# A change to a kernel

A Trainium2 kernel in raw Bass. Each change is traced through the code before it is run; then its result is given, and at the end why.

## The inputs

From the reference program:

~~~python
D_MODEL = 1024
BATCH = 1
SEQ = 512
DEPTH = 1
MIX_WIDTH = D_MODEL
MLSTM_WIDTH = MIX_WIDTH // 2
ATTN_WIDTH = MIX_WIDTH - MLSTM_WIDTH
MLSTM_HEADS = 4
MLSTM_HEAD_DIM = MLSTM_WIDTH // MLSTM_HEADS
MLSTM_QKV_BLOCK = 4
MLSTM_CONV = 5
MLSTM_CHUNK = 64
ATTN_HEAD_DIM = 64
ATTN_HEADS = ATTN_WIDTH // ATTN_HEAD_DIM
DILATED_PATTERNS = ((128, 1), (512, 4), (2048, 16))
ATTN_BLOCK = 64
REL_BUCKETS = 32
REL_MAX_DIST = 1024
N_EXPERTS = 16
EC_CAPACITY_FACTOR = 2
D_FF_EXPERT = 2 * D_MODEL
NORM_EPS = 1e-6
N_MOD = 6
PROJ_WIDTHS = (MLSTM_WIDTH, MLSTM_WIDTH, MLSTM_HEADS, MLSTM_HEADS, MLSTM_HEADS, MLSTM_HEADS,
               ATTN_WIDTH, ATTN_WIDTH, ATTN_WIDTH)
PROJ_TOTAL = sum(PROJ_WIDTHS)
DEPTH_2 = 2
N_META = 16
CHUNK = 128
PAD = (-N_META) % CHUNK
RET_HEADS = 4
RET_DK = 48
RET_DV = 96
RET_QK = RET_HEADS * RET_DK
RET_W = RET_HEADS * RET_DV
POOL_WINDOWS = (2, 4, 8, 16)
POOL_GROUP = 64
POOL_W = len(POOL_WINDOWS) * POOL_GROUP
FOX_HEADS = 6
FOX_DH = 64
def setup_inputs(seed=0):
    out = dict(first_inputs(seed))
    for name, value in second_inputs(seed + 1).items():
        if name != "x":
            out[name + "_2"] = value
    return out
def setup_inputs(seed=0):
    import zlib
    import numpy as np
    out = dict(_drawn_inputs(seed))
    spreads = {}
    factors = {'b_ada': 2.781,
     'norm1_g': 7.167,
     'conv_b': 5.921,
     'b_igate': 8.0,
     'mlstm_norm_g': 8.0,
     'mlstm_skip': 8.0,
     'q_norm_g': 8.0,
     'k_norm_g': 8.0,
     'rel_bias': 4.047,
     'norm2_g': 7.776,
     'b_router': 8.0,
     'ln_emb_g_2': 5.21,
     'ln_emb_b_2': 5.007,
     'ret_gn_g_2': 8.0,
     'ln1_g_2': 3.84,
     'ln1_b_2': 3.758,
     'ln2_g_2': 4.111,
     'ln2_b_2': 3.891}
    for name, (base, spread) in spreads.items():
        noise = np.random.default_rng([zlib.crc32(name.encode()), seed]).standard_normal(out[name].shape)
        drawn = base * np.exp(spread * noise) if base else spread * noise
        out[name] = jnp.asarray(drawn.astype(out[name].dtype))
    for name, factor in factors.items():
        out[name] = (out[name] * factor).astype(out[name].dtype)
    return out
~~~

## The kernel

This version passes the check below. Parts that the changes do not touch are left out, as marked.

~~~python
import math
from contextlib import ExitStack
import numpy as np
import concourse.bass as bass
from concourse import mybir
F32 = mybir.dt.float32
FR = mybir.dt.float32r
ALU = mybir.AluOpType
ACT = mybir.ActivationFunctionType
AX_X = mybir.AxisListType.X
P = 128
S = 512
D = 1024
KC = D // P
TT = S // P
SLOT = 4096
NSLOT = 6
MH, MD = 4, 128
GATE_AT, GATE_W = (0, 64), 104
AH, AD = 8, 64
TAPS = 5
NE, CAP, DFE = 16, 64, 2048
EPS1 = 1e-6
ROW_ADA, ROW_N1, ROW_C, ROW_N2, ROW_CW, ROW_CB, ROW_MG, ROW_SK, ROW_QG, ROW_KG = 0, 48, 56, 64, 72, 92, 96, 100, 104, 105
FIRST = 64
ROWS_A = 106
# ... lines 27 to 29 left out
ARENA = 24800
# ... lines 31 to 57 left out
    def count(self, stage, i=None):
        return self.start + (self.first[stage] + (self.size[stage] if i is None else i + 1))
# ... lines 60 to 64 left out
    def take(self, eng, banks, filled, stage, i):
        n = self.first[stage] + i
        eng.wait_ge(filled, self.start + (n + 1))
        return banks[(n + (self.start if self.base else 0)) % len(banks)]
def program(nc, a, out):
    with ExitStack() as ctx:
        def sb(name, shape):
            return ctx.enter_context(nc.sbuf_tensor(name, shape, F32))
        def sem(name):
            return ctx.enter_context(nc.semaphore(name))
        vpsum = ctx.enter_context(nc.psum_tensor("vpsum", [P, 4, 512], F32))
        apsum = ctx.enter_context(nc.psum_tensor("apsum", [P, 4, 512], F32))
        vbank = [vpsum[:, i, :] for i in range(4)]
        abank = [apsum[:, i, :] for i in range(4)]
        with ExitStack() as names:
            ring = names.enter_context(nc.sbuf_tensor("ring", [P, NSLOT, SLOT], F32))
            arena = names.enter_context(nc.sbuf_tensor("arena", [P, ARENA], F32))
# ... lines 82 to 84 left out
        with ExitStack() as names:
            names.enter_context(nc.sbuf_tensor("ring_room", [P, NSLOT, SLOT], F32))
# ... lines 87 to 93 left out
        def region(start, n, pattern, **kw):
            return arena[:, start:start + n].rearrange(pattern, **kw)
        R0 = 0
# ... lines 97 to 111 left out
        bias = region(R3 + 6144, 2 * 2 * 896, "p (a e x) -> p a e x", a=2, e=2)
# ... lines 113 to 132 left out
        def share(start, n, pattern=None, rows=P, **kw):
            part = shared[0:rows, start:start + n]
            return part.rearrange(pattern, **kw) if pattern else part
# ... lines 136 to 142 left out
        wrout = share(1888, KC * NE, "p (c e) -> p c e", e=NE)
# ... lines 144 to 146 left out
        rotm, tri = share(1840, P), share(1968, P)
        metar = sb("metar", [P, P])
        rms1 = arena[:, 23312:23824]
        negM = arena[0:40, 23824:24336]
        ident = sb("ident", [P, P])
        ones = sb("ones", [P, P])
        colsA = sb("colsA", [P, ROWS_A])
        colsB = sb("colsB", [P, ROWS_B])
        cs = sb("cs", [P, KC])
        inv32 = sb("inv32", [P, 1])
        eps1 = sb("eps1", [P, 1])
        mod = sb("mod", [P, 48])
# ... lines 159 to 161 left out
        bmask = sb("bmask", [P, 32])
        qg8 = sb("qg8", [P, 1])
# ... lines 164 to 169 stand in the diff
        bvec = arena[0:AH, R3 + 6144 + 0:R3 + 6144 + DIFFS]
        bval = sb("bval", [33, AH])
# ... lines 172 to 185 left out
        MOD_ROW_AT = {0: 11, 3: 8, 4: 9, 6: 10}
        MOD_PREV = {11: 7, 8: 11, 9: 8, 10: 9}
# ... lines 188 to 201 stand in the diff
        silu_c, cs_ready, sq_done, h_done, x_stored = sem("silu_c"), sem("cs_ready"), sem("sq_done"), sem("h_done"), sem("x_stored")
        conv_done, xc_done, wbd_done = sem("conv_done"), sem("xc_done"), sem("wbd_done")
# ... lines 204 to 210 left out
        factor_done, factor_cut, weight_done = sem("factor_done"), sem("factor_cut"), sem("weight_done")
# ... lines 212 to 218 stand in the diff
        w_ada = a["w_ada"][0].rearrange("(c p) n -> p c n", p=P)
# ... lines 220 to 222 left out
        def row_used(i):
            return v_filled, V.count(f"modrow{i}")
        q_used, k_used, v_used = (v_filled, V.count("aqT")), (v_filled, V.count("akT")), (a_filled, A.count(f"av{TT - 1}"))
        xm_used, o_used = (v_filled, V.count("xm")), (a_filled, A.count("sigo"))
# ... lines 227 to 245 left out
        def mod_buffer(i):
            return modr[:, i % 2, :] if i < 4 else rms1[:, :]
        x2 = region(4096, KC * S, "p (c t) -> p c t", c=KC)
# ... lines 249 to 255 stand in the diff
        work = arena[0:NE, M0 + 512:M0 + 1024]
        picked = arena[0:NE, M0 + 1024:M0 + 1536]
        rank = arena[0:NE, M0 + 1536:M0 + 2048]
        top8 = arena[0:NE, M0 + 2048:M0 + 2056]
        sel = region(M0 + 2560, TT * 2 * CAP, "p (t a c) -> p t a c", t=TT, a=2)
        selg = region(M0 + 3072, TT * 2 * CAP, "p (t a c) -> p t a c", t=TT, a=2)
        selT_r = arena_r[:, M0 + 3584:M0 + 3584 + S]
        xin = region(M0 + 4096, KC * CAP, "p (c n) -> p c n", c=KC)
        sg = region(M0 + 4608, 2 * 512, "p (g f) -> p g f", g=2)
        hid = region(M0 + 5632, 2 * 512, "p (g f) -> p g f", g=2)
        hidT = region(M0 + 6656, 2 * 512, "p (g j n) -> p g j n", g=2, j=4)
        ye_hi, ye_lo = arena_r[:, M0 + 7680:M0 + 7680 + D], arena_r[:, M0 + 4608:M0 + 4608 + D]
        slot_gate = sb("slot_gate", [P, 1])
        slots_iota = region(M0 + 8704, TT * 2 * CAP, "p (t a c) -> p t a c", t=TT, a=2)
        assert M0 + 9216 <= ARENA
        brout = sb("brout", [1, NE])
        g2s = sb("g2s", [P, KC])
        rst = sb("rst", [P, 3, TT])
# ... lines 274 to 280 stand in the diff
        down_done = sem("down_done")
        hT_done = sem("hT_done")
        gather_done = sem("gather_done")
# ... lines 284 to 287 left out
        xin_copied = sem("xin_copied")
# ... lines 289 to 293 left out
        acc_done = sem("acc_done")
        x3_done = sem("x3_done")
        G_BANK, U_BANK = (vbank[0], vbank[1]), (vbank[2], vbank[3])
        Y_BANK = (vbank[0], vbank[1])
        HT_BANK = (abank[0], abank[1])
        XIN_BANK, SELT_BANK = abank[2], abank[3]
# ... lines 300 to 417 left out
        tok_mean, tok_std, tok_rstd, warmed = sem("tok_mean"), sem("tok_std"), sem("tok_rstd"), sem("warmed")
# ... lines 419 to 425 stand in the diff
        fo_filled, fo_freed = sem("fo_filled"), sem("fo_freed")
# ... lines 427 to 433 stand in the diff
        def turns_before(l, u):
# ... lines 435 to 441 left out
        def _(sp):
# ... lines 443 to 447 left out
            for j in range(6):
                if j == 1:
                    sp.wait_ge(ym_done, MH)
                    sp.dma_start(arena[:, 8192:12288], x_d).then_inc(xre_in, 16)
                sp.wait_ge(v_filled, (V.count("modrow11"), V.count("mix"), V.count("mix", 3), V.count("mix", 3), V.count("mix"), V.count("mix"))[j])
# ... lines 453 to 467 left out
            def layer_unit(l, n):
                slot, at = unit_slot(l, n), 0
                if l == 0 and n < NSLOT2:
                    if n < 2:
                        sp.wait_ge(gu_done, 8 * NE)
                    else:
                        sp.wait_ge(down_done, 2 * NE - (n == 2))
# ... lines 475 to 478 left out
                rows = unit_rows(n)
# ... lines 480 to 494 left out
        def _(pool):
# ... lines 496 to 569 left out
            pool.wait_ge(v_freed, V.count(f"logits{TT - 1}"))
# ... lines 571 to 573 left out
            pool.wait_ge(v_freed, V.count(f"logits{2 * TT - 1}"))
# ... lines 575 to 579 left out
            for u in range(MH * TT):
                jt = u % TT
                for d, way in ((0, 1), (1, -1)):
                    if jt < TT - 1:
                        pool.wait_ge(factor_done, 2 * ((TT - 1) * (u // TT) + jt) + d + 1)
                    else:
                        pool.wait_ge(a_freed, A.count(f"rows{u // TT}", d))
                    diagonal = E[:, u % 2, d, jt * P:jt * P + P]
                    pool.affine_select(out=diagonal, in_=diagonal, compare_op=ALU.is_ge, fill=0.0, base=0,
                                       pattern=[[way, P]], channel_multiplier=-way).then_inc(factor_cut, 1)
# ... lines 590 to 595 stand in the diff
            for l in range(LAYERS):
                pool.dma_start(bfb[:, l, :], a["b_f_2"][l].rearrange("(o h) -> o h", o=1).broadcast_to([P, FH])).then_inc(meta_in, 16)
            pool.wait_ge(v_freed, V.count("rankE"))
            pool.wait_ge(a_freed, A.count("h2tok"))
# ... lines 600 to 609 left out
            pool.wait_ge(acc_done, 8 * NE + 1)
# ... lines 611 to 615 left out
            def link(ins):
                steps[0] += 1
                ins.then_inc(pool_step, 1)
                pool.wait_ge(pool_step, steps[0])
            for l in range(LAYERS):
# ... lines 621 to 628 left out
                pool.wait_ge(a_filled, ALl.count("ro3"))
# ... lines 630 to 663 left out
        def _(act):
# ... lines 665 to 674 left out
            def take(stage, i=0):
                return A.take(act, abank, a_filled, stage, i)
# ... lines 677 to 723 left out
            def square_qk(c):
                act.wait_ge(v_freed, V.count("aqT" if c < 4 else "akT", c % 4))
                if c >= 4:
                    act.wait_ge(qk_scaled, c - 3)
                act.activation(asq[:, c % 4, :], (aq if c < 4 else ak)[:, c % 4, :], ACT.Square).then_inc(asq_done, 1)
            def root_qk(c):
                act.activation(asq[:, c % 4, :], take(f"ss{c}")[:, :], ACT.Sqrt, bias=eps1[:, 0:1], scale=1.0 / AD).then_inc(a_freed, 1)
# ... lines 731 to 733 left out
            for t in range(TT):
                act.activation(av[:, t, :], take(f"av{t}")[:, :], ACT.Copy).then_inc(a_freed, 1)
# ... lines 736 to 744 left out
            act.activation(gates[0:40, 4, :], gates[0:40, 4, :], ACT.Exp, scale=-1.0).then_inc(expm_done, 1)
            for u in range(AU + 1):
                if u >= 1:
                    act.wait_ge(inverted, u)
                    for e in range(2):
                        x = weight[:, (u - 1) % 3, e, :]
                        act.activation(x, x, ACT.Copy, scale=ast[:, 2 * ((u - 1) % 2) + e, 3:4]).then_inc(prob_done, 1)
                if u < AU:
                    for e in range(2):
                        act.wait_ge(v_freed, V.count(f"logits{u}", e))
                        x, at = weight[:, u % 3, e, :], 2 * (u % 2) + e
                        act.activation(x, x, ACT.Exp, bias=ast[:, at, 0:1], scale=-1.0, accum_out=ast[:, at, 2:3]).then_inc(exp_done, 1)
# ... lines 757 to 762 left out
            for c in range(2 * MH):
# ... lines 764 to 769 stand in the diff
                for jt in range(TT):
                    u = h * TT + jt
                    for d in range(2):
                        b = take(f"rows{h}", d)
                        if u >= 2 and d == 0:
                            act.wait_ge(weight_done, u - 1)
                        elif u >= 2:
                            act.wait_ge(v_freed, V.count(f"score{(u - 2) // TT}", (u - 2) % TT))
# ... lines 778 to 780 left out
                        act.activation(E[:, u % 2, d, diag], b[:, diag], ACT.Relu, scale=-1.0,
                                       bias=gneg[:, jt, r:r + 1]).then_inc(act_step, 1)
                        rest = slice(jt * P + P, hi) if d == 0 else slice(0, jt * P)
                        if rest.start < rest.stop:
                            act.activation(E[:, u % 2, d, rest], b[:, rest], ACT.Exp, bias=gcol[:, jt, r:r + 1]).then_inc(act_step, 1)
# ... lines 786 to 788 left out
                        act.activation(E[:, u % 2, d, diag], E[:, u % 2, d, diag], ACT.Exp, scale=-1.0)\
                           .then_inc(factor_done if jt < TT - 1 else a_freed, 1)
            for h in range(MH):
                for t in range(TT):
                    act.wait_ge(v_freed, V.count(f"hout{h}", 2 * t + 1))
# ... lines 794 to 796 left out
                    act.activation(rms1[:, n % 4 * P:n % 4 * P + P], htok[:, t, h * P:h * P + P], ACT.Square,
                                   accum_out=hst[:, 0, 4 * h + t:4 * h + t + 1]).then_inc(hsq_done, 1)
            act.wait_ge(hsq_done, MH * TT)
            act.activation(hst[:, 1, :], hst[:, 0, :], ACT.Sqrt, bias=eps1[:, 0:1], scale=1.0 / MD).then_inc(hrms_done, 1)
# ... lines 801 to 831 stand in the diff
                    act.activation(sg[:, g, :], G_BANK[g][:, :], ACT.Silu).then_inc(silu_done, 1)
                    if g == 0:
                        act.wait_ge(selT_done, e + 1)
                        act.activation(selT_r.bitcast(FR), SELT_BANK[:, :], ACT.Copy).then_inc(selT_copied, 1)
                        act.wait_ge(gate_summed, e + 1)
                        act.activation(slot_gate[:], XIN_BANK[:, 0:1], ACT.Copy).then_inc(gate_copied, 1)
# ... lines 838 to 844 stand in the diff
                    act.activation(ye_hi[:, 512 * i:512 * i + 512].bitcast(FR), Y_BANK[i][:, :], ACT.Copy, scale=slot_gate[:, 0:1]).then_inc(ye_high, 1)
            def warm_root(n):
                act.activation(warm, eps2[:], ACT.Sqrt).then_inc(warmed, 1)
# ... lines 848 to 851 left out
            def norm(plan, k, n, bias, high=None, whole=False, between=None):
                w, t = (S, TT) if whole else (L2, 5)
                for part, stage in ((mu, f"sum{k}"), (rstd, f"sq{k}")):
                    b = plan.take(act, apair, a_filled, stage, 0)
                    act.activation(cols(part, whole), bank(b, whole), ACT.Copy).then_inc(a_freed, 1)
                act.wait_ge(a_freed, plan.count(f"tok{k}"))
                act.activation(tokst[:, 4, 0:t], tokst[:, 3, 0:t], ACT.Sqrt, bias=eps2[:, 0:1], scale=1.0).then_inc(tok_std, 1)
                for part, stage in ((mu, f"mean{k}"), (rstd, f"rstd{k}")):
                    b = plan.take(act, apair, a_filled, stage, 0)
                    act.activation(part[:, 0:w], flat(b)[:, 0:w], ACT.Copy).then_inc(a_freed, 1)
                for c in range(KC):
                    act.wait_ge(scaled, KC * n + c + 1)
                    dst = H[:, c, 0:w] if high is None else high[:, c, 0:w].bitcast(FR)
                    act.activation(dst, H[:, c, 0:w], ACT.Identity, bias=bias[:, c:c + 1], scale=1.0).then_inc(normed, 1)
                    if c == 2 and between is not None:
                        between()
            def weights_high(l, n):
# ... lines 869 to 871 left out
                act.activation(unit_part(l, n, True).bitcast(FR), unit_part(l, n, False, wring), ACT.Copy).then_inc(w_high, 1)
# ... lines 873 to 883 left out
                def take(stage, i=0):
                    return ALl.take(act, apair, a_filled, stage, i)
# ... lines 886 to 1007 left out
        def _(dve):
            steps = [0]
            def link(ins):
                steps[0] += 1
                ins.then_inc(dve_step, 1)
                dve.wait_ge(dve_step, steps[0])
            def take(stage, i=0):
                return V.take(dve, vbank, v_filled, stage, i)
# ... lines 1016 to 1028 left out
            dve.tensor_copy(colsA[:, 0:FIRST], take("colsA")[:, 0:FIRST]).then_inc(v_freed, 1)
# ... lines 1030 to 1094 left out
            for q, way in ((0, 1), (32, -1)):
                rows = slice(q, q + 8)
                Bc = gates[rows, 4, ::way]
                link(dve.tensor_tensor_scan(Bc, gates[rows, 2, ::way], gates[rows, 1, ::way], 0.0, ALU.mult, ALU.add))
            for q, way in ((0, 1), (32, -1)):
                rows = slice(q, q + 8)
# ... lines 1101 to 1161 left out
            for u in range(AU + 2):
                if 1 <= u <= AU:
                    inverse(u - 1)
                if u < AU:
# ... lines 1166 to 1168 left out
                    for e in range(2):
                        if u >= 3:
                            dve.wait_ge(turn_full[e], u - 2)
                        dve.tensor_tensor_reduce(out=weight[:, u % 3, e, :], in0=take(f"logits{u}", e)[:, :], in1=bias[:, pr % 2, e, P * qt:P * qt + S],
                                                 scale=1.0, scalar=3e38, op0=ALU.add, op1=ALU.min,
# ... lines 1174 to 1199 left out
            for h in range(MH):
                if h + 1 < MH:
                    weighted(h + 1)
                for t in range(TT):
# ... lines 1204 to 1213 left out
                    dve.wait_ge(v_freed, V.count(f"hout{h}", 2 * t))
                    dve.scalar_tensor_tensor(hn, vpsum[:, k + 1, 0:MD], den[:, 1, 1:2], hn, ALU.mult, ALU.add).then_inc(v_freed, 1)
                    dve.wait_ge(v_freed, V.count(f"hout{h}", 2 * t + 1))
            dve.wait_ge(hrms_done, 1)
            link(dve.reciprocal(hst[:, 2, :], hst[:, 1, :]))
# ... lines 1219 to 1225 left out
            for h in range(MH):
                link(dve.tensor_scalar(xc[h], xc[h], colsA[:, ROW_SK + h:ROW_SK + h + 1], None, ALU.mult))
                b = take("ymT", h)
                dve.scalar_tensor_tensor(yT[:, h, :], b[:, :], colsA[:, ROW_MG + h:ROW_MG + h + 1], xc[h],
                                         ALU.mult, ALU.add).then_inc(v_freed, 1)
                dve.wait_ge(v_freed, V.count("ymT", h))
                dve.tensor_tensor(yT[:, h, :], yT[:, h, :], sigo[:, h, :], ALU.mult).then_inc(ym_done, 1)
# ... lines 1233 to 1253 stand in the diff
            dve.wait_ge(rexp_done, 1)
            link(dve.reduce_sum(rst[:, 1, :], rlog[:], AX_X))
            link(dve.reciprocal(rst[:, 2, :], rst[:, 1, :]))
            dve.tensor_tensor(affT[:, :, 0:NE], rlog[:], by_token(rst[:, 2, :], NE), ALU.mult).then_inc(aff_done, 1)
            dve.tensor_copy(aff, take("affE")[0:NE, :]).then_inc(v_freed, 1)
            dve.wait_ge(v_freed, V.count("affE"))
# ... lines 1260 to 1273 stand in the diff
                    return x.rearrange("p t a c -> p t (a c)")
                dve.tensor_tensor(flat(sel), flat(slots_iota), rankT[:, :, bass.ds(e, 1)].broadcast_to([P, TT, 2 * CAP]),
                                  ALU.is_equal).then_inc(sel_done, 1)
# ... lines 1277 to 1283 stand in the diff
                    dve.wait_ge(silu_done, 2 * e + g + 1)
                    dve.tensor_tensor(hid[:, g, :], sg[:, g, :], U_BANK[g][:, :], ALU.mult).then_inc(hid_done, 1)
# ... lines 1286 to 1291 stand in the diff
                                             ALU.mult, ALU.subtract).then_inc(ye_low, 1)
                for c in range(KC):
                    dve.wait_ge(scatter_done, 8 * e + c + 1)
                    dve.tensor_tensor(acc[:, c, :], acc[:, c, :], OUT_BANK[c % 4][:, :], ALU.add).then_inc(acc_done, 1)
            dve.wait_ge(acc_done, 8 * NE + 1)
            steps2 = [0]
            def link2(ins):
                steps2[0] += 1
                ins.then_inc(dve2, 1)
                dve.wait_ge(dve2, steps2[0])
            def norm(plan, k, src, gain, n, bias=None, whole=False):
                w, t = (S, TT) if whole else (L2, 5)
                def center(c):
                    dve.tensor_tensor(src[:, c, 0:w], src[:, c, 0:w], mu[:, 0:w], ALU.add).then_inc(centered, 1)
                def scale(c):
                    dve.wait_ge(centered, KC * n + c + 1)
                    dve.scalar_tensor_tensor(H[:, c, 0:w], src[:, c, 0:w], gain[:, c:c + 1], rstd[:, 0:w], ALU.mult, ALU.mult).then_inc(scaled, 1)
                def stream_low(c):
                    dve.wait_ge(normed, KC * n + c + 1)
                    dve.scalar_tensor_tensor(h_lo[:, c, 0:w].bitcast(FR), H[:, c, 0:w], bias[:, c:c + 1], h_hi[:, c, 0:w],
                                             ALU.add, ALU.subtract).then_inc(h_low, 1)
                b = plan.take(dve, apair, a_filled, f"tok{k}", 0)[:, 0, :]
                minus, second, square, var, std = (tokst[:, i, 0:t] for i in range(5))
                dve.tensor_scalar(minus, b[:, 0:t], -1.0 / D, None, ALU.mult).then_inc(tok_mean, 1)
# ... lines 1316 to 1321 left out
                dve.reciprocal(second, std).then_inc(tok_rstd, 1)
# ... lines 1323 to 1352 left out
            for l in range(LAYERS):
                VLl, ALl = VL.layer(l), AL.layer(l)
                def take(stage, i=0):
                    return VLl.take(dve, vpair, v_filled, stage, i)
# ... lines 1357 to 1367 left out
                for j in range(4):
# ... lines 1369 to 1374 left out
                    if j < 2:
                        for s in range(2):
                            rows = slice(64 * s, 64 * s + 64)
# ... lines 1378 to 1492 left out
        def _(pe):
            def vclaim(stage, i=0):
                return V.claim(pe, vbank, v_freed, stage, i)
            def aclaim(stage, i=0):
                return A.claim(pe, abank, a_freed, stage, i)
# ... lines 1498 to 1609 left out
            def attention_logits(u):
                pr, qt = divmod(u, TT)
                for e in range(2):
                    rows = slice(AD * e, AD * e + AD)
# ... lines 1614 to 1654 left out
            for m in range(2 * MH):
                pe.wait_ge(xc_done, m % MH + 1)
                pe.matmul(aclaim("qkm", m)[:, :], wbd[m // MH][:, m % MH, :], xc[m % MH], start=True, stop=True).then_inc(a_filled, 1)
            def memory_scores(h):
                for d in range(2):
                    b = aclaim(f"rows{h}", d)
                    r = 36 * d + h
                    pe.matmul(b[:, :], ident[0:40, r:r + 1].broadcast_to([40, P]), negM[:], start=True, stop=True).then_inc(a_filled, 1)
                for jt in range(TT):
                    b = vclaim(f"score{h}", jt)
                    if jt == 0:
                        pe.wait_ge(a_freed, A.count("qkm"))
                    pe.matmul(b[:, :], km[:, h, jt * P:jt * P + P], qm[:, h, :], start=True, stop=True).then_inc(v_filled, 1)
            memory_scores(0)
            for h in range(MH):
                if h + 1 < MH:
                    memory_scores(h + 1)
                for t in range(TT):
                    for d in range(2):
                        b = vclaim(f"hout{h}", 2 * t + d)
# ... lines 1675 to 1677 left out
                        else:
                            pe.wait_ge(v_freed, V.count(f"score{h}", max(tiles)))
# ... lines 1680 to 1684 left out
            for h in range(MH):
                b = vclaim("ymT", h)
                for t in range(TT):
                    pe.wait_ge(hnorm_done, TT * h + t + 1)
                    last = pe.transpose(b[:, t * P:t * P + P], htok[:, t, h * P:h * P + P], ident[:])
                last.then_inc(v_filled, 1)
# ... lines 1691 to 1696 stand in the diff
                if g == 0:
                    dense_by_chunk([vclaim("mix", m) for m in range(4)], w, (y_hi, f_lo), v_filled, output_ready, (4, 5, 6, 7, 0, 1, 2, 3))
# ... lines 1699 to 1737 stand in the diff
                pe.wait_ge(sel_done, 2 * n - 1)
                for c in range(KC):
                    for t in range(TT):
                        last = pe.matmul(XIN_BANK[:, CAP * c:CAP * c + CAP], h2tok[:, t, c * P:c * P + P], sel[:, t, 0, :],
                                         start=t == 0, stop=t == TT - 1)
                last.then_inc(gather_done, 1)
# ... lines 1744 to 1746 left out
            def up(e, j, banks):
                for r in range(4):
                    w = expert_weights(e, j + r)
                    for c in range(2):
                        for g in range(2):
                            for blk in range(2):
                                at = DFE * c + 1024 * g + 512 * blk
                                last = pe.matmul(banks[g][CAP * blk:CAP * blk + CAP, :], xin[:, 2 * r + c, :],
# ... lines 1755 to 1771 left out
            with pe.Fori(0, NE) as e:
                pe.wait_ge(xin_copied, e + 1)
# ... lines 1774 to 1813 left out
            def first_moments(plan, k, src, squares, n, ready, whole=False):
                sums = plan.claim(pe, apair, a_freed, f"sum{k}", 0)
                strips(sums, src, range(4), ready, whole)
                squared = plan.claim(pe, apair, a_freed, f"sq{k}", 0)
                strips(squared, squares, range(4), squares_ready(n), whole)
                return sums, squared
            def last_moments(plan, k, banks, src, squares, n, ready, whole=False):
                t = TT if whole else 5
                sums, squared = banks
# ... lines 1823 to 1845 left out
            for l in range(LAYERS):
                VLl, ALl = VL.layer(l), AL.layer(l)
                def vclaim(stage, i=0):
                    return VLl.claim(pe, vpair, v_freed, stage, i)
                def aclaim(stage, i=0):
                    return ALl.claim(pe, apair, a_freed, stage, i)
# ... lines 1852 to 1866 left out
                def project_tokens(b, w, t):
                    for c in range(KC):
                        for i, (w_, x) in enumerate(terms(w, stream_r[:, KC * L2:HR], stream_r[:, 0:KC * L2 + P])):
                            rows = x[:, L2 * c + P * t:L2 * c + P * t + P]
# ... lines 1871 to 1976 left out
                def scores(u):
# ... lines 1978 to 1981 left out
                    for x0, x1 in ((0, min(w, S)), (S, w)):
                        if x1 > x0:
                            for e in range(2):
                                rows = slice(64 * e, 64 * e + 64)
# ... lines 1986 to 2025 left out
                def keep_clock(pr, i):
                    drained = FP * l + pr - (i == TT)
                    if i == 0:
                        return
                    if drained >= 1:
                        pe.wait_ge(fo_freed, drained)
                    for c in range(3):
                        pe.matmul(abank[3][:, :], ident_r[:].bitcast(FR), h_hi[:, c, 0:S].bitcast(FR), start=True, stop=True)
# ... lines 2034 to 2094 left out
    count = sum(((n % dil == 0) & (n // dil <= win // (2 * dil))).astype(np.int64) for win, dil in ((128, 1), (512, 4), (2048, 16)))
# ... lines 2096 to 2135 left out
~~~

## The check

Each version is built for the chip and then run in the instruction-level simulator with its race detector on. The run must end, and the outputs must be finite and agree with the reference within bounds. A version can fail by a data race, a semaphore race, a deadlock, NaN or inf, wrong values, a read of memory that it has not written, or a refusal by the build. The simulator fills memory that was never written with NaN and refuses most reads of bytes that still belong to an earlier tile.

## Change 1, to the kernel above

~~~diff
--- before.py
+++ after.py
@@ -164,6 +164,7 @@
         ast = sb("ast", [P, 4, 4])
         hst = sb("hst", [P, 3, 16])
         den = sb("den", [P, 2, 2])
+        shift_d = nc.dram_tensor("shift_d", (KC, P), F32, kind="Internal").ap()
         bvec_d = nc.dram_tensor("bvec_d", (AH, DIFFS), F32, kind="Internal").ap()
         x_d = nc.dram_tensor("x_d", (P, KC * S), F32, kind="Internal").ap()
         btab = arena[0:33, R3 + 6144 + 1024:R3 + 6144 + 1024 + DIFFS]
@@ -188,14 +189,13 @@
         V = Plan([("xT", KC), ("colsA", 1)] + first_mods() + [("aqT", 4), ("akT", 4), ("colsA2", 1), ("colsB", 1), ("bvec", 3),
                   ("xm", MH)] + mod_stages(4, 8) + [("gcol", 2)] + list(attention_stages())
                  + [("vm", TT)] + [("score0", TT)] + [st for h in range(MH) for st in [(f"score{h + 1}", TT), (f"hout{h}", 2 * TT)] if st[0] != f"score{MH}"]
-                 + [("ymT", MH), ("mix", KC), ("route", TT), ("affE", 1), ("rankE", 1)])
+                 + [("ymT", MH), ("shiftE", 1), ("mix", KC), ("route", 1), ("affE", 1), ("rankE", 1)])
         A = Plan([("ms1p", 1), ("ms1", 1), ("gates", 1)] + [st for t in range(TT) for st in [(f"av{t}", 1), (f"ss{t}", 1)]] + [(f"ss{c}", 1) for c in range(4, 8)]
                  + [("sigo", MH), ("qkm", 2 * MH)] + [(f"rows{h}", 2) for h in range(MH)]
-                 + [("ms2p", 1), ("ms2", 1), ("h2tok", 2 * TT)])
+                 + [("ms2p", 1), ("rtp", 1), ("h2tok", 2 * TT)])
         v_filled, v_freed = sem("v_filled"), sem("v_freed")
         a_filled, a_freed = sem("a_filled"), sem("a_freed")
         loaded = [sem(f"loaded{i}") for i in range(NSLOT)]
-        mod_used = sem("mod_used")
         vecA_in, vecB_in, x_in, gate_in, wraw_in, bias_in = sem("vecA_in"), sem("vecB_in"), sem("x_in"), sem("gate_in"), sem("wraw_in"), sem("bias_in")
         pool_const, dve_const = sem("pool_const"), sem("dve_const")
         dve_step, act_step = sem("dve_step"), sem("act_step")
@@ -212,7 +212,7 @@
         hsq_done, hrms_done, hnorm_done, ym_done = sem("hsq_done"), sem("hrms_done"), sem("hnorm_done"), sem("ym_done")
         out_sem = sem("out_sem")
         h_high, h_low1, in_high, in_low = sem("h_high"), sem("h_low1"), sem("in_high"), sem("in_low")
-        h_used, qk_scaled, h_normed, wgate_in, wgate_done, gate_out, q_low, h2_scaled = sem("h_used"), sem("qk_scaled"), sem("h_normed"), sem("wgate_in"), sem("wgate_done"), sem("gate_out"), sem("q_low"), sem("h2_scaled")
+        h_used, qk_scaled, h_normed, wgate_in, wgate_done, gate_out, q_low = sem("h_used"), sem("qk_scaled"), sem("h_normed"), sem("wgate_in"), sem("wgate_done"), sem("gate_out"), sem("q_low")
         wgate_rows = arena[:, 24336:24336 + KC * 16].rearrange("p (c n) -> p c n", c=KC)
         y_high, y_low, out_high, out_low = sem("y_high"), sem("y_low"), sem("out_high"), sem("out_low")
         w_in = a["w_in"][0].rearrange("(c p) n -> p c n", p=P)
@@ -249,7 +249,10 @@
         xre = region(8192, KC * S, "p (c t) -> p c t", c=KC)
         h2tok = region(8192, TT * D, "p (t d) -> p t d", t=TT)
         sq2 = region(12288, KC * S, "p (c t) -> p c t", c=KC)
-        h2T = region(R0, KC * S, "p (c t) -> p c t", c=KC)
+        z = region(16384, KC * S, "p (c t) -> p c t", c=KC)
+        wroutg, fold, shiftE = share(768, KC * 32, "p (c m) -> p c m", c=KC), share(1024, NE), share(1040, NE)
+        shift_rows = share(1064, KC)
+        rstd2, exp_table, route_parts = share(1056, TT), share(1060, 1), arena[:, 23824:24336]
         acc = region(R0, KC * S, "p (c t) -> p c t", c=KC)
         M0 = 12288
         aff = arena[0:NE, M0:M0 + S]
@@ -274,7 +277,8 @@
         rlog = sb("rlog", [P, TT, NE])
         affT = sb("affT", [P, TT, NE + 1])
         rankT = sb("rankT", [P, TT, NE + 1])
-        rout_in, xre_in, sq2_done, h2_done = sem("rout_in"), sem("xre_in"), sem("sq2_done"), sem("h2_done")
+        rout_in, xre_in, sq2_done, z_done = sem("rout_in"), sem("xre_in"), sem("sq2_done"), sem("z_done")
+        shift_out, shift_in, route_set, route_copied, rstd_done, topk_step = sem("shift_out"), sem("shift_in"), sem("route_set"), sem("route_copied"), sem("rstd_done"), sem("topk_step")
         rexp_ready, rexp_done, aff_done, rank_done = sem("rexp_ready"), sem("rexp_done"), sem("aff_done"), sem("rank_done")
         iota_done = sem("iota_done")
         gu_done = sem("gu_done")
@@ -419,7 +423,7 @@
         centered, sqx_done, scaled, normed = sem("centered"), sem("sqx_done"), sem("scaled"), sem("normed")
         rot_done, o_centered, o_sq, o_var = sem("rot_done"), sem("o_centered"), sem("o_sq"), sem("o_var")
         o_rms, o_normed = sem("o_rms"), sem("o_normed")
-        f_ln, c_done, pooled, pool_step = sem("f_ln"), sem("c_done"), sem("pooled"), sem("pool_step")
+        f_ln, pooled, pool_step = sem("f_ln"), sem("pooled"), sem("pool_step")
         fprob_done, fnorm_done, mask_done = sem("fprob_done"), sem("fnorm_done"), sem("mask_done")
         turn_filled, turn_freed = (sem("turnA_filled"), sem("turnB_filled")), (sem("turnA_freed"), sem("turnB_freed"))
         turnM_filled, turnM_freed = sem("turnM_filled"), sem("turnM_freed")
@@ -427,7 +431,7 @@
         w_high, w_low, h_low = sem("w_high"), sem("w_low"), sem("h_low")
         m_high, m_low, hid_high, hid_low = sem("m_high"), sem("m_low"), sem("hid_high"), sem("hid_low")
         f_sum, f_log, tri_done = sem("f_sum"), sem("f_log"), sem("tri_done")
-        dve2, act2, q_zero, meta_done, out_in = sem("dve2"), sem("act2"), sem("q_zero"), sem("meta_done"), sem("out_in")
+        dve2, q_zero = sem("dve2"), sem("q_zero")
         RET_OFF = (0, 512, 896, 1152, 1280)
         def fox_width(i):
             return (P, META + P * (i + 1)) if i < TT else (META, META)
@@ -590,6 +594,8 @@
             pool.wait_ge(ym_done, MH)
             pool.iota(slots_iota, pattern=[[0, TT * 2], [1, CAP]], base=1, channel_multiplier=0,
                       allow_small_or_imprecise_dtypes=True).then_inc(iota_done, 1)
+            pool.wait_ge(v_filled, V.count("mix"))
+            pool.memset(arena[:, R0:R0 + 4096], 0.0).then_inc(acc_done, 1)
             pool.dma_start(metar[:], a["meta_2"].rearrange("t (c p) -> (t c) p", p=P)).then_inc(meta_in, 16)
             pool.dma_start(winv[:], a["const_winv"]).then_inc(meta_in, 16)
             pool.dma_start(wcorr[:], a["const_wcorr"]).then_inc(meta_in, 16)
@@ -764,6 +770,10 @@
                 b = take("qkm", c)
                 act.activation((qm if c < MH else km)[:, c % MH, :], b[:, :], ACT.Copy,
                                scale=1.0 if c < MH else 1.0 / math.sqrt(MD)).then_inc(a_freed, 1)
+            act.dma_start(wrout[:], a["w_router"][0].rearrange("(c p) e -> p c e", p=P)).then_inc(rout_in, 16)
+            act.dma_start(brout[:], a["b_router"]).then_inc(rout_in, 16)
+            act.wait_ge(v_freed, V.count("modcol7"))
+            act.dma_start(shift_d.rearrange("c p -> p c"), mod[:, 24:32]).then_inc(shift_out, 16)
             act.wait_ge(gneg_done, 1)
             steps = 2
             for h in range(MH):
@@ -801,31 +811,31 @@
             for h in range(MH):
                 act.wait_ge(ym_done, h + 1)
                 act.activation(y_hi[:, h, :].bitcast(FR), yT[:, h, :], ACT.Copy).then_inc(y_high, 1)
-            act.dma_start(wrout[:], a["w_router"][0].rearrange("(c p) e -> p c e", p=P)).then_inc(rout_in, 16)
-            act.dma_start(brout[:], a["b_router"]).then_inc(rout_in, 16)
+            def scaled_rows(c):
+                act.activation(z[:, c, :], x2[:, c, :], ACT.Copy, scale=g2s[:, c:c + 1]).then_inc(z_done, 1)
+            act.wait_ge(shift_out, 16)
+            act.dma_start(shift_rows, shift_d.rearrange("c p -> (c p)").rearrange("(p c) -> p c", c=KC)).then_inc(shift_in, 16)
+            act.wait_ge(route_set, 4)
             for c in range(KC):
                 act.wait_ge(v_freed, V.count("mix", c))
                 act.activation(sq2[:, c, :], x2[:, c, :], ACT.Square).then_inc(sq2_done, 1)
+                if c >= 1:
+                    scaled_rows(c - 1)
             act.activation(rms1[:], take("ms2p")[:, :], ACT.Copy).then_inc(a_freed, 1)
-            b = take("ms2")
-            act.activation(rms1[:], b[:, :], ACT.Sqrt, bias=eps1[:, 0:1], scale=1.0 / D).then_inc(a_freed, 1)
-            for c in range(KC):
-                act.wait_ge(h2_scaled, c + 1)
-                act.activation(h2T[:, c, :], h2T[:, c, :], ACT.Identity, bias=mod[:, 24 + c:25 + c], scale=1.0).then_inc(h2_done, 1)
+            scaled_rows(KC - 1)
+            b = V.take(act, vbank, v_filled, "route", 0)
+            act.wait_ge(route_copied, 1)
+            act.activation(rst[:, 1, :], b[:, TT * NE:TT * NE + TT], ACT.Sqrt, bias=eps1[:, 0:1], scale=1.0 / D).then_inc(a_freed, 1)
+            act.activation(exp_table, eps1[:], ACT.Exp)
+            act.wait_ge(rexp_ready, 1)
+            act.activation(rlog[:], rlog[:], ACT.Exp).then_inc(rexp_done, 1)
+            act.wait_ge(rstd_done, 1)
             def token_rows(i):
                 b = take("h2tok", i)
                 rows = h2tok[:, i // 2, :].rearrange("p (c q) -> p q c", c=KC)[:, 64 * (i % 2):64 * (i % 2) + 64, :]
-                act.activation(rows, b[:, :].rearrange("p (q c) -> p q c", c=KC), ACT.Copy).then_inc(a_freed, 1)
-            for i in range(2):
+                act.activation(rows, b[:, :].rearrange("p (q c) -> p q c", c=KC), ACT.Copy, scale=rstd2[:, i // 2:i // 2 + 1]).then_inc(a_freed, 1)
+            for i in range(2 * TT):
                 token_rows(i)
-            act.wait_ge(rexp_ready, 1)
-            act.activation(rlog[:], rlog[:], ACT.Exp).then_inc(rexp_done, 1)
-            for i in range(2, 2 * TT):
-                token_rows(i)
-            def copy_tokens(n):
-                act.wait_ge(gather_done, n)
-                act.activation(arena[:, M0 + 4096:M0 + 4608], XIN_BANK[:, :], ACT.Copy).then_inc(xin_copied, 1)
-            copy_tokens(1)
             with act.Fori(0, NE) as e:
                 for g in range(2):
                     act.wait_ge(gu_done, 8 * e + 4)
@@ -838,7 +848,6 @@
                 for g in range(2):
                     act.wait_ge(hT_done, 2 * e + g + 1)
                     act.activation(arena[:, M0 + 6656 + 512 * g:M0 + 7168 + 512 * g], HT_BANK[g][:, :], ACT.Copy).then_inc(hT_copied, 1)
-                copy_tokens(e + 2)
                 act.wait_ge(down_done, 2 * e + 2)
                 for i in range(2):
                     act.wait_ge(gate_copied, e + 1)
@@ -1233,21 +1242,29 @@
                 if h >= 1:
                     output_low(h - 1)
             output_low(MH - 1)
+            link(dve.scalar_tensor_tensor(g2s[:], mod[:, 32:40], 1.0, colsA[:, ROW_N2:ROW_N2 + 8], ALU.add, ALU.mult))
+            link(dve.memset(wroutg, 0.0))
+            dve.wait_ge(rout_in, 32)
+            dve.tensor_tensor(wroutg[:, :, 0:NE], wrout, g2s[:].rearrange("p (c o) -> p c o", o=1).broadcast_to([P, KC, NE]), ALU.mult).then_inc(route_set, 1)
+            for q in range(1, 4):
+                dve.tensor_tensor(fold, ident[:, 0:NE] if q == 1 else fold, ident[:, 32 * q:32 * q + NE], ALU.add).then_inc(route_set, 1)
+                dve.wait_ge(route_set, q + 1)
+            dve.tensor_copy(shiftE, take("shiftE")[:, 0:NE]).then_inc(v_freed, 1)
             dve.wait_ge(xre_in, 16)
             for c in range(KC):
                 dve.scalar_tensor_tensor(x2[:, c, :], take("mix", c)[:, :], mod[:, 16 + c:17 + c], xre[:, c, :],
                                          ALU.mult, ALU.add).then_inc(v_freed, 1)
-            link(dve.scalar_tensor_tensor(g2s[:], mod[:, 32:40], 1.0, colsA[:, ROW_N2:ROW_N2 + 8], ALU.add, ALU.mult))
-            dve.wait_ge(a_freed, A.count("ms2"))
-            link(dve.reciprocal(rms1[:], rms1[:]))
-            for c in range(KC):
-                dve.scalar_tensor_tensor(h2T[:, c, :], x2[:, c, :], g2s[:, c:c + 1], rms1[:], ALU.mult, ALU.mult).then_inc(h2_scaled, 1)
-            for t in range(TT):
-                dve.tensor_copy(rlog[:, t, :], take("route", t)[:, 0:NE]).then_inc(v_freed, 1)
-            dve.wait_ge(v_freed, V.count("route"))
-            link(dve.reduce_max(rst[:, 0, :], rlog[:], AX_X))
             def by_token(x, width):
                 return x.rearrange("p (t o) -> p t o", o=1).broadcast_to([P, TT, width])
+            dve.tensor_copy(route_parts, A.take(dve, abank, a_filled, "rtp", 0)[:, :]).then_inc(route_copied, 1)
+            b = take("route")
+            dve.wait_ge(a_freed, A.count("rtp"))
+            dve.reciprocal(rstd2, rst[:, 1, :]).then_inc(rstd_done, 1)
+            dve.wait_ge(rstd_done, 1)
+            dve.tensor_tensor(rlog[:], b[:, 0:TT * NE].rearrange("p (t e) -> p t e", e=NE), by_token(rstd2, NE), ALU.mult).then_inc(v_freed, 1)
+            dve.wait_ge(v_freed, V.count("route"))
+            link(dve.tensor_tensor(rlog[:], rlog[:], shiftE.rearrange("p (o e) -> p o e", o=1).broadcast_to([P, TT, NE]), ALU.add))
+            link(dve.reduce_max(rst[:, 0, :], rlog[:], AX_X))
             dve.tensor_tensor(rlog[:], rlog[:], by_token(rst[:, 0, :], NE), ALU.subtract).then_inc(rexp_ready, 1)
             link(dve.memset(affT[:], 0.0))
             link(dve.memset(rankT[:], 0.0))
@@ -1260,14 +1277,15 @@
             for r in range(CAP // 8):
                 left = aff if r == 0 else work
                 link(dve.max(top8, left))
-                link(dve.match_replace(out=work, in_to_replace=top8, in_values=left, imm_value=-1.0))
+                dve.match_replace(out=work, in_to_replace=top8, in_values=left, imm_value=-1.0).then_inc(topk_step, 1)
+                dve.wait_ge(topk_step, r + 1)
             link(dve.tensor_scalar(picked, work, 0.0, None, ALU.is_lt))
             link(dve.tensor_tensor_scan(work, picked, picked, 0.0, ALU.add, ALU.max))
             dve.tensor_tensor(work, work, picked, ALU.mult).then_inc(rank_done, 1)
             dve.tensor_copy(rankT[:, :, 0:NE], take("rankE")[:, 0:TT * NE].rearrange("p (t e) -> p t e", e=NE)).then_inc(v_freed, 1)
             dve.wait_ge(v_freed, V.count("rankE"))
             dve.wait_ge(a_freed, A.count("h2tok"))
-            dve.memset(arena[:, R0:R0 + 4096], 0.0).then_inc(acc_done, 1)
+            dve.wait_ge(acc_done, 1)
             dve.wait_ge(iota_done, 1)
             def select(n, e):
                 def flat(x):
@@ -1277,7 +1295,13 @@
                 dve.wait_ge(sel_done, 2 * n - 1)
                 dve.tensor_tensor(flat(selg), flat(sel), affT[:, :, bass.ds(e, 1)].broadcast_to([P, TT, 2 * CAP]),
                                   ALU.mult).then_inc(sel_done, 1)
+            def token_columns(n):
+                dve.wait_ge(gather_done, n)
+                dve.tensor_tensor(xin, XIN_BANK.rearrange("p (c n) -> p c n", c=KC), shift_rows.rearrange("p (c o) -> p c o", o=1).broadcast_to([P, KC, CAP]),
+                                  ALU.add).then_inc(xin_copied, 1)
             select(1, 0)
+            dve.wait_ge(shift_in, 16)
+            token_columns(1)
             with dve.Fori(0, NE) as e:
                 for g in range(2):
                     dve.wait_ge(gu_done, 8 * e + 8)
@@ -1286,6 +1310,7 @@
                     if g == 0:
                         dve.wait_ge(selT_done, e + 1)
                         select(e + 2, e + 1)
+                token_columns(e + 2)
                 for i in range(2):
                     dve.wait_ge(ye_high, 2 * e + i + 1)
                     dve.scalar_tensor_tensor(ye_lo[:, 512 * i:512 * i + 512].bitcast(FR), Y_BANK[i][:, :], slot_gate[:, 0:1], ye_hi[:, 512 * i:512 * i + 512],
@@ -1691,6 +1716,20 @@
             def output_ready(c):
                 if c < 4:
                     pe.wait_ge(y_low, c + 1)
+            b = vclaim("shiftE")
+            pe.wait_ge(rout_in, 32)
+            for c in range(KC):
+                pe.matmul(b[:, 0:NE], mod[:, 24 + c:25 + c].broadcast_to([P, P]), wrout[:, c, :], start=c == 0, stop=False)
+            pe.matmul(b[:, 0:NE], ones[0:1, :], brout[:], start=False, stop=True).then_inc(v_filled, 1)
+            pe.wait_ge(route_set, 4)
+            squared, routed = aclaim("ms2p"), aclaim("rtp")
+            def row_sums(c):
+                pe.wait_ge(sq2_done, c + 1)
+                q = 32 * (c % 4)
+                for b, w, x in ((squared, ones[:, 0:32], sq2), (routed, wroutg[:, c, :], x2)):
+                    last = pe.matmul(b[q:q + 32, :], w, x[:, c, :], start=c < 4, stop=c >= 4)
+                    if c == KC - 1:
+                        last.then_inc(a_filled, 1)
             for g in range(2):
                 pe.wait_ge(out_low, 2 * g + 2)
                 w = chunks(ring_r[:, OUT_HIGH_SLOT[g], :]), chunks(ring_r[:, SLOT_OF[f"out{g}"], :])
@@ -1699,39 +1738,45 @@
                 else:
                     for m in range(4):
                         dense(vclaim("mix", 4 + m), w, (y_hi, f_lo), m, v_filled)
-            b = aclaim("ms2p")
-            for c in range(KC):
-                pe.wait_ge(sq2_done, c + 1)
-                q = 32 * (c % 4)
-                last = pe.matmul(b[q:q + 32, :], ones[:, 0:32], sq2[:, c, :], start=c < 4, stop=c >= 4)
-            last.then_inc(a_filled, 1)
-            b = aclaim("ms2")
+                        row_sums(m)
+            for c in range(4, KC):
+                row_sums(c)
+            b = vclaim("route")
             pe.wait_ge(a_freed, A.count("ms2p"))
-            pe.matmul(b[:, :], inv32[:].broadcast_to([P, P]), rms1[:], start=True, stop=True).then_inc(a_filled, 1)
-            pe.wait_ge(rout_in, 32)
-            routes = [vclaim("route", t) for t in range(TT)]
-            for c in range(KC):
-                pe.wait_ge(h2_done, c + 1)
-                for t in range(TT):
-                    pe.matmul(routes[t][:, 0:NE], h2T[:, c, t * P:t * P + P], wrout[:, c, :], start=c == 0, stop=False)
             for t in range(TT):
-                pe.matmul(routes[t][:, 0:NE], ones[0:1, :], brout[:], start=False, stop=True).then_inc(v_filled, 1)
-            for i in range(2 * TT):
+                pe.matmul(b[:, TT * NE + t:TT * NE + t + 1], rms1[:, t * P:t * P + P], inv32[:], start=True, stop=True)
+            pe.wait_ge(route_copied, 1)
+            for t in range(TT):
+                last = pe.matmul(b[:, NE * t:NE * t + NE], route_parts[:, t * P:t * P + P], fold, start=True, stop=True)
+            last.then_inc(v_filled, 1)
+            def token_rows(i):
+                pe.wait_ge(z_done, 4 * (i % 2) + 4)
                 b = aclaim("h2tok", i)
                 for j in range(4):
                     c = 4 * (i % 2) + j
-                    last = pe.transpose(b[:, j * P:j * P + P], h2T[:, c, (i // 2) * P:(i // 2) * P + P], ident[:])
+                    last = pe.transpose(b[:, j * P:j * P + P], z[:, c, (i // 2) * P:(i // 2) * P + P], ident[:])
                 last.then_inc(a_filled, 1)
+            for i in range(2):
+                token_rows(i)
             b = vclaim("affE")
             pe.wait_ge(aff_done, 1)
             for t in range(TT):
                 last = pe.transpose(b[0:NE, t * P:t * P + P], affT[:, t, 0:NE], ident[:])
             last.then_inc(v_filled, 1)
+            for i in range(2, 2 * TT):
+                token_rows(i)
+            pe.wait_ge(a_freed, A.count("h2tok"))
+            def keep_clock():
+                pe.matmul(abank[3][:, :], ident[:], x2[:, 0, :], start=True, stop=True)
+            for r in range(CAP // 8):
+                pe.wait_ge(topk_step, r + 1)
+                keep_clock()
             b = vclaim("rankE")
             pe.wait_ge(rank_done, 1)
             for t in range(TT):
                 last = pe.transpose(b[:, NE * t:NE * t + NE], work[:, t * P:t * P + P], ident[0:NE, 0:NE])
             last.then_inc(v_filled, 1)
+            keep_clock()
             pe.wait_ge(v_freed, V.count("rankE"))
             pe.wait_ge(a_freed, A.count("h2tok"))
             def gather(n):
~~~

### Trace

1. The diff, hunk by hunk.
- Adds the DRAM tensor `shift_d` (KC,P).
- Plans: V gains `shiftE` and `route` shrinks from 4 to 1. In A, `ms2` becomes `rtp`.
- Semaphores: `mod_used`, `h2_scaled`, `h2_done`, `c_done`, `act2`, `meta_done` and `out_in` go. `z_done`, `shift_out`, `shift_in`, `route_set`, `route_copied`, `rstd_done` and `topk_step` come.
- Buffers: `h2T` goes. `z` takes arena 16384:20480. `wroutg`, `fold`, `shiftE`, `rstd2`, `exp_table` and `shift_rows` take shared 768:1072. `route_parts` takes arena 23824:24336.
- Pool now clears `acc`.
- ACT: early router loads, `shift_d` store and load, `z`, a root from the `route` bank, scaled `h2tok` copies. `copy_tokens` goes.
- DVE: folded weights, new router arithmetic, `topk_step`, `token_columns`.
- PE: `shiftE`, interleaved `row_sums`, one `route` bank, `token_rows`, `keep_clock`.

2. Router algebra. The old logits were (x2·g·r + s)·W + b. `wroutg` holds g·W in columns 0:16 of 32, the rest zeroed by a linked memset. `routed` takes chunks 0 and 4 on rows 0:32, 1 and 5 on 32:64, and so on. `fold` sums ident columns e, 32+e, 64+e and 96+e, so `route_parts`ᵀ@`fold` adds the four strips. `shiftE` gives s·W + b on every partition, through `mod[:, 24 + c:25 + c].broadcast_to([P, P])` and `ones[0:1, :]` with `brout`. The sum r·(x2·gW) + shiftE equals the old logits.

3. Accumulation bits. Does `start=c < 4` on one strip clear another strip? The Trainium skill (PSUM page) makes the clearing per bank and per written 32-partition quadrant. The strips are 32 rows at 0, 32, 64 and 96, so each start clears its own. In `route`, every matmul has start and stop and none accumulates later. Clearing bits leaves columns 64:68 intact.

4. Statistics. `squared` holds each strip's sum on 32 equal rows. `rms1` slice as weights against `inv32` gives the token's sum of squares in column 64+t. ACT takes the root with scale 1/D and eps. DVE inverts into `rstd2[:, t]`, tokens on partitions, as the `h2tok` copy's per-partition scale needs.

5. Order inside the `route` bank. ACT takes `v_filled` for `route`, incremented after the last matmul, then reads 64:68 and increments `a_freed`. DVE waits `a_freed >= A.count("rtp")` before reading the bank. The two reads are therefore not simultaneous. Is `a_freed` correct though DVE reads the `rtp` bank? ACT waits `route_copied` 1 before its increment, so `rtp` counts as freed only after DVE's copy. The increments are one each for `ms2p` and `rtp`, both from ACT.

6. `route_set`: the wroutg product gives 1, fold q=1 gives 2 with a wait for 2, then 3, then 4. Each fold step is waited before it is read in place. PE and ACT wait 4, which covers `wroutg`, `fold` and, earlier in DVE order and linked, `g2s`. `wrout` and `brout` are awaited with `rout_in` 32 on both DVE and PE.

7. Deadlock at the start of mix. Turns run ymT 0..3, shiftE, mix 0..7, route. With four banks, mix 3 needs `shiftE` freed. DVE frees it before the mix loop, after `route_set`, needing `rout_in` (ACT issued it much earlier) and PE's shiftE fill, which precedes mix. Mix 4..7 need mix 0..3 freed; DVE needs only `xre_in`. `row_sums(0)` needs `sq2_done` 1; ACT needs `route_set` 4 and mix 0 freed. No cycle appears.

8. Deadlock after mix. ACT takes `ms2p` after sq2 7, then frees it, then writes z 7. PE waits `ms2p`, then `route_copied`, which needs only `rtp` filled. PE fills h2tok 0 and 1 and waits `aff_done`. DVE subtracts, ACT exponentiates before any `token_rows`, DVE gives `aff_done`. PE then fills h2tok 2..7 as ACT drains. A turns ms2p, rtp, h2tok0, h2tok1 fill four banks; h2tok2 needs ms2p freed, already so. It closes.

9. `z` lifetime. PE token row 0 waits `z_done` 4, row 1 waits 8. `xin` starts at M0+4096=16384, exactly z chunk 0. DVE writes it after `gather_done` 1, and PE gathers after `a_freed` reaches all h2tok, so the transposes are over. `sq2` (12288:16384) and `aff` at 12288: `aff` is written after `affE`, which follows the row sums in PE order. Most tenants of 16384:20480 before z have their definitions left out.

10. `route_parts` lies on `negM`. The last `rows3` matmul precedes `rtp` in PE order, and the copy waits `a_filled` for `rtp`. Closed.

11. `shared` 768:1072 and the earlier `wrout` load at 1888:2016: the map is partly left out. The load comes after all eight `qkm` takes. The printed lines neither show an occupant then nor exclude one. The new pieces 768:1024, 1024:1040, 1040:1056, 1056:1060, 1060:1061 and 1064:1072 are disjoint.

12. Shift layout. `h2tok` copy puts feature 8q+c at column c·128+q, so XIN partition q, block c is feature 8q+c. `shift_rows[p, c]` is flat element 8p+c of `shift_d`, whose flat index c·128+p holds the feature of `mod[p, 24+c]`. They match. The load waits `shift_out` 16, and `token_columns(1)` follows the `shift_in` 16 wait. The DMA page requires such a wait. The store has one-element runs, 8 per partition, few descriptors. Chunks 24:32 belong to modcol 6 and 7 by four columns each, and the wait names modcol7.

13. Empty slots. Each expert selects 8·8=64 tokens, equal to CAP, so every slot has weight one and adding the shift once is right. The extra trip n=17 uses the zero column of `rankT`; its `xin` is finite and unused.

14. `xin` in the loop. DVE writes trip e+2 after `gu_done >= 8e+8`, so all up products of e have read it. PE waits `xin_copied >= e+1`. Could gather(e+2) depend on later DVE work? It needs `sel_done`, given by `select(e + 2, ...)` above it. The old ACT waited for this same gather before making `ye_high`, so gather precedes what needs ye. ACT's `slot_gate` read against the DVE read: the gather must follow `gate_copied` to keep the gate; that line is left out.

15. `acc` clearing. Pool waits `v_filled` for all mix, so PE has read its operands. `acc_done` gets 1 from Pool; DVE waits it before adding. Later increments are DVE's only, so values 1 and above are unambiguous. Mix does not wait on Pool's later DMAs.

16. `keep_clock` writes `abank[3]` after all h2tok are freed; no other engine reads it until SELT, which PE writes afterwards. `x2` chunk 0 and `ident` are written. `topk_step` has one incrementer, and the wait r+1 replaces the link before the next max.

17. Operands. Each new DVE op has at most one PSUM input, DMA and Pool touch no PSUM, and matmul widths are at most 512. The `exp_table` write has no reader and has its own word.

18. Weighing. Nothing printed fails. The riskiest new access is the `xin` write by DVE, closed by `gu_done, 8 * e + 8` and `gather_done`. What remains uncertain is earlier tenants of z and the shared words, left out. The forecast is a pass.

Verdict before the run: it passes the check (chance of passing: 82 in 100).

### Result

The version was refused by the build.

~~~text
ValueError: Your last dimension for shift_d ap.ap=[[1, 128], [128, 8]] isn't contiguous! This results in O(n) DMAs for 1 element each. Fix or silence with `dma_start(..., allow_slow_non_contiguous=True)` or `with nc.allow_non_contiguous_dma(reason=...)`, which add [1, 1] padding
  line 2178, in kernel: program(nc, aps, out)
  line 669, in program: @block.scalar
  line 776, in _: act.dma_start(shift_d.rearrange("c p -> p c"), mod[:, 24:32]).then_inc(shift_out, 16)
~~~

## Trying a fix

The message rejects the added store of `mod[:, 24:32]`. `shift_d` has rows of 128, so `shift_d.rearrange("c p -> p c")` is `[[1, 128], [128, 8]]`: its last dimension takes 8 elements 128 apart, one element per descriptor. Storing partition-major would only move the stride to the load, which needs feature 8p+c at `shift_rows[p, c]`. The repair must therefore turn the data on chip instead of silencing the refusal. PE transposes the eight columns into unused columns of the `shiftE` bank, before that group's first start. DVE copies the 8 by 128 result into `metar`, which Pool loads only after mix. ACT then stores whole contiguous rows and loads contiguous rows of 8. That `metar` is free until then is likely; it rests on left-out lines.

~~~diff
--- before.py
+++ after.py
@@ -773,6 +773,4 @@
             act.dma_start(wrout[:], a["w_router"][0].rearrange("(c p) e -> p c e", p=P)).then_inc(rout_in, 16)
             act.dma_start(brout[:], a["b_router"]).then_inc(rout_in, 16)
-            act.wait_ge(v_freed, V.count("modcol7"))
-            act.dma_start(shift_d.rearrange("c p -> p c"), mod[:, 24:32]).then_inc(shift_out, 16)
             act.wait_ge(gneg_done, 1)
             steps = 2
@@ -814,7 +812,8 @@
             def scaled_rows(c):
                 act.activation(z[:, c, :], x2[:, c, :], ACT.Copy, scale=g2s[:, c:c + 1]).then_inc(z_done, 1)
+            act.wait_ge(route_set, 5)
+            act.dma_start(shift_d, metar[0:KC, :]).then_inc(shift_out, 16)
             act.wait_ge(shift_out, 16)
             act.dma_start(shift_rows, shift_d.rearrange("c p -> (c p)").rearrange("(p c) -> p c", c=KC)).then_inc(shift_in, 16)
-            act.wait_ge(route_set, 4)
             for c in range(KC):
                 act.wait_ge(v_freed, V.count("mix", c))
@@ -1250,5 +1249,8 @@
                 dve.tensor_tensor(fold, ident[:, 0:NE] if q == 1 else fold, ident[:, 32 * q:32 * q + NE], ALU.add).then_inc(route_set, 1)
                 dve.wait_ge(route_set, q + 1)
-            dve.tensor_copy(shiftE, take("shiftE")[:, 0:NE]).then_inc(v_freed, 1)
+            b = take("shiftE")
+            dve.tensor_copy(metar[0:KC, :], b[0:KC, P:2 * P]).then_inc(route_set, 1)
+            dve.wait_ge(route_set, 5)
+            dve.tensor_copy(shiftE, b[:, 0:NE]).then_inc(v_freed, 1)
             dve.wait_ge(xre_in, 16)
             for c in range(KC):
@@ -1718,4 +1720,5 @@
                     pe.wait_ge(y_low, c + 1)
             b = vclaim("shiftE")
+            pe.transpose(b[0:KC, P:2 * P], mod[:, 24:32], ident[:])
             pe.wait_ge(rout_in, 32)
             for c in range(KC):
~~~

Both DRAM accesses now end in contiguous runs, and element c·128+p still holds `mod[p, 24+c]`. The fifth `route_set` count orders the DVE copy before the store and before the bank is freed. ACT's `shift_out` wait precedes `sq2_done` 3, which PE awaits before the last mix fill that releases Pool's `metar` load. Remaining risks are an unseen user of `metar`, an unseen tenant of the shared words or `z`, and a fault hidden behind the refusal. Chance of passing: 77 in 100.

The patched version passed the check.

The run confirms that the refusal is gone, and the check found no other fault in the patched version; the patched version was not run on a chip. The statement before the run that the repair must turn the data on chip is too strong: the message also offers an explicit override, which was not tried. The patch cures the fault. The store now waits for `route_set` 5 and is issued just before ACT's wait for `shift_out`, which stood before the first square already, so the early issue of the store is given up. That `metar` was free was guessed from left-out lines; no hunk was tested alone.

## Why change 1 failed

The rule that decides the case is the builder's: in raw Bass it raises ValueError for a DMA view whose last dimension is strided, unless the call or its context explicitly allows it. The refusal comes from the message. The Trainium skill's DMA page says that such a dimension lowers to one descriptor per element and should be rearranged. Before the change no store of the shift existed: ACT added it straight from `mod`, as the per-partition `bias=mod[:, 24 + c:25 + c]`.

On a chip. The build refuses this version, so no program exists and nothing reaches a chip.

The trace in hindsight. Step 12 reached the line and closed it wrongly: "The store has one-element runs, 8 per partition, few descriptors." It saw the faulty pattern and measured it only against descriptor quantity. The DMA page's rule on a non-contiguous last dimension should have raised the question of refusal. The printed `wrout` load, `"(c p) e -> p c e"`, keeps `e` contiguous last and gives the contrast.

Step 17 asked whether DMA touches PSUM, not whether each DMA view is legal. Step 18's "Nothing printed fails" follows from those two. Its named risk, the `xin` write, was not what the build objected to. The layout arithmetic in step 12 holds, and the patched version keeps both the DRAM order and the reload view; only the way the data reaches `shift_d` had to change.

To carry over. When a change adds a DMA through a rearranged DRAM tensor, write out its [step, count] list and check that the last dimension has step 1 or that the call carries the explicit override. A small transfer does not excuse a strided one.
